# A change to a kernel

A Trainium2 kernel in raw Bass. Each change is traced through the code before it is run; then its result is given, and at the end why.

## The inputs

From the reference program:

~~~python
D_MODEL = 1024
BATCH = 1
SEQ = 512
DEPTH = 2
D_MIX = D_MODEL
CHUNK = 128
A_GROUPS = 4
A_WIDTH = D_MIX // 4
A_HEAD = A_WIDTH // A_GROUPS
B_GROUPS = 4
B_WIDTH = D_MIX // 4
CONV_W = 3
C_HEADS = 4
C_WIDTH = D_MIX // 2
C_HEAD = C_WIDTH // C_HEADS
ROPE_BASE = 10000.0
D_PROJ = 2 * A_WIDTH + 3 * B_WIDTH + 4 * C_WIDTH
D_FF = 2816
MACARON = 0.5
EPS = 1e-6
N_EVEN = (DEPTH + 1) // 2
N_ODD = DEPTH // 2
POOL_DIM = D_MODEL // 2
POOL_WINDOWS = (2, 4, 8, 16)
N_POOL_GROUPS = len(POOL_WINDOWS)
POOL_GROUP_DIM = POOL_DIM // N_POOL_GROUPS
MLA_HEADS = 8
QK_NOPE_DIM = 64
QK_ROPE_DIM = 32
QK_DIM = QK_NOPE_DIM + QK_ROPE_DIM
V_HEAD_DIM = 64
Q_LORA_RANK = 256
KV_LORA_RANK = 128
Q_BLOCK = 128
EVEN_IN_DIM = POOL_DIM + Q_LORA_RANK + KV_LORA_RANK + QK_ROPE_DIM
EVEN_MIX_DIM = POOL_DIM + MLA_HEADS * V_HEAD_DIM
LRU_WIDTH = D_MODEL
LRU_HEADS = 4
LRU_HEAD_DIM = LRU_WIDTH // LRU_HEADS
CONV_WIDTH = 4
LRU_C = 8.0
MEM_TOKENS = 256
MEM_HEADS = 4
RMS_EPS = 1e-6
def setup_inputs(seed=0):
    out = dict(first_inputs(seed))
    for name, value in second_inputs(seed + 1).items():
        if name != "x":
            out[name + "_2"] = value
    return out
def setup_inputs(seed=0):
    import zlib
    import numpy as np
    out = dict(_drawn_inputs(seed))
    spreads = {}
    factors = {'ev_norm_2': 4.138,
     'ev_pool_scale_2': 4.693,
     'ev_q_norm_2': 8.0,
     'ev_kv_norm_2': 8.0,
     'od_norm_2': 4.72,
     'od_b_rgate_2': 8.0,
     'od_b_igate_2': 8.0,
     'xa_norm_x_2': 8.0,
     'xa_norm_mem_2': 8.0,
     'ffn_norm_2': 3.138,
     'final_norm_2': 2.792}
    for name, (base, spread) in spreads.items():
        noise = np.random.default_rng([zlib.crc32(name.encode()), seed]).standard_normal(out[name].shape)
        drawn = base * np.exp(spread * noise) if base else spread * noise
        out[name] = __import__('jax').numpy.asarray(drawn.astype(out[name].dtype))
    for name, factor in factors.items():
        out[name] = (out[name] * factor).astype(out[name].dtype)
    return out
~~~

## The kernel

This version passes the check below. Parts that the changes do not touch are left out, as marked.

~~~python
from contextlib import ExitStack
import numpy as np
import concourse.bass as bass
from concourse import mybir
F32 = mybir.dt.float32
F32R = mybir.dt.float32r
I32 = mybir.dt.int32
ALU = mybir.AluOpType
ACT = mybir.ActivationFunctionType
AX = mybir.AxisListType
P = 128
SEQ = 512
D = 1024
# ... lines 14 to 22 left out
MEM = 256
NEG = -1e30
Y_ORDER = (2, 0, 1, 4, 5, 3, 6, 7)
ALL_Y = tuple(range(KD))
C_HEADS = 4
MLA_HEADS = 8
NOPE = 64
ROPE = 32
QK = NOPE + ROPE
XH = 4
LRU_HEADS = 4
LRU_C = 8.0
X_UNITS = [(kind, n, j) for pair in range(2) for kind, per in (("xq", 2), ("xk", 2), ("xv", 4))
           for n in (range(2 * pair, 2 * pair + 2) if per == 2 else (pair,)) for j in range(per)]
X_EARLY = 3
M3_UNITS = [("m3x", t) for t in range(5)] + [("m3w", 0), ("m3x", 5), ("m3x", 6), ("m3w", 1), ("m3x", 7), ("m3w", 2),
                                              ("m3g", 0), ("m3g", 1), ("m3w", 3)] + [("m3g", t) for t in range(2, 8)]
M1_UNITS = (0, 1, 2, 3, 20, 21, 22, 5, 6, 7, 23, 9, 10, 11, 24, 13, 14, 15, 25, 17, 18, 19)
F_STAGE = (0, 2, 3, 5, 8, 11)
M1_STAGE = (1, 4)
M2_STAGE = 6
XA_STAGE = (7, 10)
M3_STAGE = 9
IN_PARTS = (1, 2, 3, 4, 5, 8, 11)
# ... lines 47 to 53 stand in the diff
    if i in F_STAGE:
        return [U["down", F_STAGE.index(i), 2, m] for m in range(KD)]
    if i in M1_STAGE:
        return [U["o1", M1_STAGE.index(i), m] for m in range(KD)]
    if i in XA_STAGE:
        return [U["xo", XA_STAGE.index(i), m] for m in range(KD)]
    return [U["o3", m] for m in range(KD)]
def column_plan():
    layer = {}
    at = 0
    for name, n in (("ffn1", 8), ("mix", 8), ("ffn2", 8), ("next", 8), ("next_too", 8), ("vnorm", 2), ("conv", 6),
                    ("gn", 4)):
        layer[name] = at
        at += n
    layer["all"] = at
    rest = {}
    at = 0
    for name, n in (("first", 8), ("final1", 8), ("qn", 2), ("kvn", 1), ("pool", 4), ("od", 8),
                    ("cw", 32), ("cb", 8), ("br", 8), ("bi", 8), ("lam", 8), ("xax", 16), ("xam", 16),
                    ("ffn", 16), ("final2", 8), ("freq", 1), ("sign", 1)):
        rest[name] = at
        at += n
    rest["all"] = at
    return layer, rest
LCOL, RCOL = column_plan()
def unit_order():
    out = []
    def ffn(f):
        for c in range(3):
            for m in range(*F_RUNS[c]):
                out.extend([("gate", f, m), ("up", f, m)])
# ... lines 85 to 104 left out
    ffn(5)
    return {key: n for n, key in enumerate(out)}
U = unit_order()
NU = len(U)
BY_VECTOR = {U["gate", 0, 0], U["up", 0, 0], U["gate", 0, 1]} | {U[key] for key in M3_UNITS[2:]} | {
    U[kind, a, n, j] for kind, n, j in X_UNITS for a in range(2) if kind != "xq"}
def sevens(f):
    out = []
    for c in range(3):
        out += [("tile", m) for m in range(max(F_RUNS[c][0], PLAIN[f]), F_RUNS[c][1])]
        if c < 2:
            out += [("down", c, j) for j in range(KD // 2)]
    return out
SEQS = [sevens(f) for f in range(6)]
def rows(f, s):
    item = SEQS[f][s]
    if item[0] == "tile":
        return U["up", f, item[1]], U["gate", f, item[1]]
    return U["down", f, item[1], 2 * item[2]], U["down", f, item[1], 2 * item[2] + 1]
def block_tiles(f, s):
    item = SEQS[f][s]
    return KD // 2 if item[0] == "tile" else (F_PARTS[item[1]][1] - F_PARTS[item[1]][0]) // 2
# ... lines 127 to 133 stand in the diff
        return ("seven", f, s, 7 if row == 2 else 2)
    return ("used", u)
SQUARES_IN_BANK = tuple(i for i in range(11) if i != M2_STAGE)
BEHIND = {residual_units(i)[0] + m: ("gx" if i in SQUARES_IN_BANK else "acc", i, m - 3) for i in range(12) if i != M2_STAGE
          for m in range(X_EARLY + 1, KD if i == F_STAGE[5] else KD + 2)}
def low_part(u):
    return ("lo_by_vector" if u in BY_VECTOR else "lo", u)
SHARED = {
    "f_vector": "s13 s13_lo s2 s4 s24_lo c1 c22 turned_parts turned_lo part_sum turned_h",
    "f_scalar": "s13_hi s24_hi snap1 snap5 snap6 gained turned_hi hh turned_h_hi turned_h_hi_first",
    "f_pool": "silu_scaled hidden turned_h_lo turned_h_lo_first part_pool",
    "m1_vector": "ga ws rot_table gsum gsq centred diagonal col_rstd vsum vbias z0 ginv vn hinv ret_n ret_g y1h y1 rot_c rot_s rot_in rope gg sm "
                 "sg ret qx state rsq_lo gbias gm cg cg2 z cv cvR cy",
    "m1_scalar": "gelu csq groot hroot vtok ktok silu1 rsq rsq_hi",
    "m1_tensor": "hvar vdone kturn kv1 score1 inner gturn gmix",
    "m2_vector": "acc2 angle rope_table Rn c rk rk_s rk_c rk_turned cadd kv_rstd cn q_rstd latent pads pooled ub win "
                 "knope_odd pool_in pool_lo rot_a rot_b rot_q x_scaled",
    "m2_scalar": "sq2 sin Rn_root csq2 kvroot qroot ch pooled_hi knope V pool_hi qnope",
    "m2_tensor": "fsum kvsum qsum kv_up q_up pool_up",
    "attend_vector": "mask2 mx2_raw mx2 recip2 pn2 y2",
    "attend_scalar": "exp2 pt2 y2h",
    "attend_tensor": "score2 turn2 pv2",
# ... lines 156 to 177 left out
    def at(self, name, *event):
        return self.handle(SEMAPHORE.get(name, name)), self.known[(name, *event)] if self.known else 1
class Memory:
# ... lines 181 to 202 left out
        self.bank = [ctx.enter_context(nc.psum_tensor(f"bank{n}", [P, 512], F32)) for n in range(4)]
        self.banks56, self.banks47 = (ctx.enter_context(nc.psum_tensor(name, [P, 1024], F32)) for name in ("banks56", "banks47"))
# ... lines 205 to 264 left out
    def memory_tiles(self, a):
        outer = self.stack
        with ExitStack() as st:
# ... lines 268 to 275 left out
            out |= self.group(f"xa{a}", [
                ("pr0", NB * MEM, F32), ("pr1", NB * MEM, F32), ("pth", 2 * SEQ, F32R), ("ptl", 2 * SEQ, F32R),
                ("Rm", MEM, F32), ("mx0", NB, F32), ("mx1", NB, F32), ("sums0", NB, F32), ("sums1", NB, F32),
                ("rows", 4 * NB, F32)])
# ... lines 280 to 299 left out
def hidden_tile(M, T, m):
    if m >= PAIRED:
        k = m - PAIRED
# ... lines 303 to 310 left out
def hidden_cols(m):
    return HALF if m < PAIRED and m % 2 == 0 else SEQ
# ... lines 313 to 326 left out
    name, at = {6: ("xax", 0), 7: ("ffn", 0), 8: ("od", 0), 9: ("xax", 8), 10: ("ffn", 8), 11: ("final2", 0)}[i]
    return lambda m: M.rc(name, at + m)
CHUNK_DECAY = [(1.0 - 2.0 ** (-5 - h)) ** P for h in range(C_HEADS)]
ROW_AT = [P * i * (i + 1) // 2 for i in range(NB + 1)]
WIDE = [(i + 1) * P for i in range(NB)]
# ... lines 332 to 341 left out
def score_part(bank, i, a=0, b=None):
    at = SCORE_AT[i][1]
    return bank[SCORE_AT[i][0]][:, at + a:at + (WIDE[i] if b is None else b)]
def tensor_program(pe, S, M):
    bank = M.bank
# ... lines 347 to 358 left out
        hi, lo = M.whi[u % SLOTS], M.wlo[u % SLOTS]
# ... lines 360 to 372 left out
        hi, lo = M.whi[u % SLOTS], M.wlo[u % SLOTS]
# ... lines 374 to 393 left out
        lo = M.wlo[U[key] % SLOTS]
# ... lines 395 to 402 left out
        hi, lo = M.whi[u % SLOTS], M.wlo[u % SLOTS]
# ... lines 404 to 414 left out
    def norm(i):
        if i in IN_PARTS:
            b = claim(7, "root", i)
# ... lines 418 to 423 left out
        total(("root", i), M.acc[:, :]).then_inc(*S.tick("sum", i))
# ... lines 425 to 456 left out
        hi, lo = M.whi[u % SLOTS], M.wlo[u % SLOTS]
# ... lines 458 to 475 left out
    def ffn(f):
# ... lines 477 to 481 left out
        def plain(m):
            project(("gate", f, m), next_bank("silu", f, m)[:, :], i if m == 0 else None)
            b = next_bank("t", f, m)
            high(("up", f, m), b[:, :])
            if m == 0:
                norm(i)
            low(("up", f, m), b[:, :])
# ... lines 489 to 501 left out
        def operands(s):
            item = SEQS[f][s]
# ... lines 504 to 511 left out
        def pairs_of(c):
            return range(F_PARTS[c][0] // 2, F_PARTS[c][1] // 2)
        def fourth(s):
            x, u = bank[BANK["x7", f, s]], rows(f, s)[1]
# ... lines 516 to 518 left out
        def sixth(s, x, arrive=None):
            pe.wait_ge(*S.at("s24_hi", f, s))
            pe.wait_ge(*S.at("snap1", f, s))
            product(6, s, (seq(T[f"sh{s % 2}"], 1), seq(T[f"sl{s % 2}"], 1)), ("s24_lo", f, s), x[:, 0:HALF], False, arrive)
        def seven(s):
            item, (u1, u2) = SEQS[f][s], rows(f, s)
# ... lines 525 to 527 left out
            if item[0] == "tile":
                x_read, y_read = ("silu", f, item[1]), ("t", f, item[1])
                if s == 0:
                    arrive[5] = [("turned_lo", f, k) for k in range(4)]
            else:
                x_read, y_read = ("part_sum", f, item[1], 2 * item[2] + 1), ("part_sum", f, item[1], 2 * item[2])
                if item[2] == 0:
                    ps = pairs_of(item[1])
                    arrive = {1: [("hidden", f, 2 * p) for p in ps], 5: [("turned_h_lo_first", f, p) for p in ps],
                              2: [("hidden", f, 2 * p + 1) for p in ps], 6: [("turned_h_lo", f, p) for p in ps]}
# ... lines 538 to 541 left out
            pe.wait_ge(*S.at("s13_hi", f, s))
            product(5, s, (seq(M.whi[second], 0), seq(M.wlo[second], 0)), ("s13_lo", f, s), y[:, HALF:], True, arrive.get(5))
# ... lines 544 to 551 left out
            product(3, s, (seq(sh, 2), seq(sl, 2)), ("s24_lo", f, s), y[:, HALF:], False)
            pe.wait_ge(*S.at("snap6", f, s))
            product(7, s, (seq(M.whi[second], 1), seq(M.wlo[second], 1)), ("s13_lo", f, s), x[:, 0:HALF], False)
        if f == 0:
            a, b = next_bank("silu", 0, 0), next_bank("t", 0, 0)
            high(("gate", 0, 0), a[:, :], [("gx", i - 1, k) for k in range(KD)])
            high(("up", 0, 0), b[:, :])
            low(("gate", 0, 0), a[:, :])
            low(("up", 0, 0), b[:, :])
            norm(i)
        for m in range(0 if f else 1, PLAIN[f]):
            plain(m)
        for s in range(len(SEQS[f])):
            seven(s)
        ks = range(*F_PARTS[2])
        pairs, arrive = [hidden_tile(M, T, k) for k in ks], [("hidden", f, k) for k in ks]
        banks = []
        for m in range(X_EARLY):
            banks.append(next_bank("xs", i, m))
            part(("down", f, 2, m), banks[m][:, :], pairs, range(0, 6), True, False, arrive if m == 0 else None)
            if m == 0:
                fourth(len(SEQS[f]) - 1)
# ... lines 574 to 679 left out
    def mixer2():
# ... lines 681 to 686 left out
        sums = claim(6, "Rn_root")
        pe.matmul(sums[:, :], M.ones[:, :], M.R[:, :], start=True, stop=False)
        pe.matmul(sums[:, :], M.epsilons[:, :], M.acc[:, :], start=False, stop=True).then_inc(*S.tick("fsum"))
# ... lines 690 to 762 left out
        def begin(m):
            b = claim(BANK["xs", M2_STAGE, m], "xs", M2_STAGE, m)
            part(("o2", m), b[:, :], pairs, (0, 1, 4, 5, 2), True, False, arrive if m == 0 else None)
# ... lines 766 to 804 left out
        begin(0)
        turn(6, (2,))
        begin(1)
        turn(7)
        pool(3)
        begin(2)
# ... lines 811 to 818 left out
    def memory(a):
        i, T = XA_STAGE[a], M.xa[a]
        mp = [(seq(T["mh"], k, MEM), seq(T["ml"], k, MEM)) for k in range(KD)]
        def token_norm():
            b = claim(7, "root", i)
# ... lines 824 to 935 left out
        def begin(m):
            banks.append(next_bank("xs", i, m))
            part(("xo", a, m), banks[m][:, :], pairs, range(0, 4), True, False, arrive if m == 0 else None)
        begin(0)
        begin(1)
        attend(2)
        turn(3)
        begin(2)
# ... lines 944 to 1013 left out
def scalar_program(act, S, M, T_in):
    bank = M.bank
    def split_hi(u):
        if u >= NU:
            return
        r = u % SLOTS
        act.wait_ge(*S.at(f"loaded{r}", u))
        if u >= SLOTS:
            act.wait_ge(*S.at(*freed(u - SLOTS)))
        act.activation(M.whi[r][:, :], M.raw[r][:, :], ACT.Copy).then_inc(*S.tick("hi", u))
    def ahead(key):
        split_hi(U[key] + AHEAD)
    def root(i):
        act.wait_ge(*S.at("sum", i))
        act.wait_ge(*(S.at("rstd", i - 1) if i else S.at("acc", -1, KD - 1)))
        act.activation(M.sd[:, :], bank[7][:, :], ACT.Sqrt, bias=EPS, scale=1.0 / D).then_inc(*S.tick("root", i))
    def take_gain(f, p):
        if p:
            act.wait_ge(*S.at("turned_parts", f, p - 1))
        act.activation(bank[4][:, 0:HALF], of_half(M.x, 1, 2 * p), ACT.Copy,
                       scale=gain_after(M, F_STAGE[f] - 1)(2 * p)).then_inc(*S.tick("gained", f, p))
    def turn_hi(f, p):
        act.wait_ge(*S.at("turned_parts", f, p))
        for n in range(2):
            act.activation(seq(M.f[f]["th"], 2 * p + n), bank[5 + n][:, :], ACT.Copy, scale=-1.0 if n else 1.0).then_inc(
                *S.tick("turned_hi", f, p))
    def residual(i, keys):
        per, gain = len(keys) // KD, gain_after(M, i)
        if i == M3_STAGE - 1:
            act.wait_ge(*S.at("hidden", 4, KF - 1))
            act.dma_start(M.m3["pos"][:, :], T_in["pos"]).then_inc(*S.tick("pos3", by=16))
        if i == M2_STAGE - 1:
            act.wait_ge(*S.at("hidden", 3, KF - 1))
            act.dma_start(M.m2["rsin"][:, :].bitcast(I32), T_in["pos"]).then_inc(*S.tick("pos2", by=16))
        for m in range(KD):
# ... lines 1049 to 1051 left out
            if i == M3_STAGE - 1 and m == 2:
                act.wait_ge(*S.at("lam", "ready"))
                act.activation(M.m3["lt"][:, 0:8], M.m3["lt"][:, 0:8], ACT.Exp, scale=-1.0).then_inc(*S.tick("lam_exp"))
# ... lines 1055 to 1062 left out
            if i == F_STAGE[5] and m == KD - 1:
                for t in range(2):
                    act.activation(seq(M.x, t), seq(M.x, t), ACT.Copy, scale=M.rc("final2", t)).then_inc(*S.tick("xgain", t))
# ... lines 1066 to 1069 left out
            if i < F_STAGE[5]:
                act.activation(seq(M.gxh, m), seq(M.x, m), ACT.Copy, scale=gain(m)).then_inc(*S.tick("gxh", i, m))
# ... lines 1072 to 1074 left out
            if i == M2_STAGE - 1:
                act.wait_ge(*S.at("acc2", m - 1))
                act.activation(M.sd[:, :], seq(M.x, m), ACT.Square, scale=M.rc("final1", m)).then_inc(*S.tick("sq2", m))
# ... lines 1078 to 1081 left out
    def fresh():
# ... lines 1083 to 1085 left out
        for m in range(KD):
            act.wait_ge(*S.at(f"x_tile{m}"))
            act.activation(seq(M.gxh, m), seq(M.x, m), ACT.Copy, scale=M.rc("first", m)).then_inc(
                *S.tick("gxh_act", m))
            if m == 1:
                split_hi(0)
        split_hi(1)
# ... lines 1093 to 1096 left out
    def ffn(f):
        i, T = F_STAGE[f], M.f[f]
        def silu(m):
            act.wait_ge(*S.at("a", f, m))
            if m:
                act.wait_ge(*S.at("t", f, m - 1))
            act.activation(T["s"][:, :], x_bank(bank, f, m)[:, :], ACT.Silu).then_inc(*S.tick("silu", f, m))
        def hidden_hi(m):
            act.wait_ge(*S.at("t", f, m))
            if m % 2 == 0 and 0 < m < PLAIN[f] - 1:
                act.wait_ge(*S.at("used", U["up", f, PLAIN[f] - 1]))
            act.activation(hidden_tile(M, T, m)[0], T["u"][:, m % 2 * SEQ:m % 2 * SEQ + hidden_cols(m)], ACT.Copy).then_inc(
                *S.tick("hh", f, m))
        def turned_hidden_hi(m):
            p = m // 2
            hi = turned_tile(T, p)[0]
            if m == F_PARTS[0][1]:
                return
            if m % 2 == 0 or m - 1 == F_PARTS[0][1]:
                act.wait_ge(*S.at("turned_h", f, p, 0))
                act.activation(hi[:, 0:HALF], M.xsd[:, 0:HALF], ACT.Copy).then_inc(*S.tick("turned_h_hi_first", f, p))
            if m % 2 == 0:
                return
            act.wait_ge(*S.at("turned_h", f, p))
            act.activation(hi[:, HALF:], M.xsd[:, HALF:], ACT.Copy).then_inc(*S.tick("turned_h_hi", f, p))
        def s13_hi(s):
            u = rows(f, s)[1]
            cols = block_tiles(f, s) * P
            act.wait_ge(*S.at("s2", f, s))
            act.wait_ge(*S.at(*freed(u - SLOTS)))
            act.activation(both(M.whi[u % SLOTS][:, :], cols), both(M.banks47[:, :], cols), ACT.Copy).then_inc(
                *S.tick("s13_hi", f, s))
        def s24_hi(s):
            cols = block_tiles(f, s) * P
            act.wait_ge(*S.at("s4", f, s))
            act.wait_ge(*(S.at("seven", f, s - 2, 3) if s >= 2 else S.at("turned_lo", f, 3)))
            act.activation(both(T[f"sh{s % 2}"][:, SEQ:], cols), both(M.banks56[:, :], cols), ACT.Copy).then_inc(
                *S.tick("s24_hi", f, s))
        def m22_hi(s):
            u = rows(f, s)[1]
            act.wait_ge(*S.at(f"loaded{u % SLOTS}", u))
            act.wait_ge(*(S.at("seven", f, s - 2, 4) if s >= 2 else S.at("turned_lo", f, 3)))
            act.activation(seq(T[f"sh{s % 2}"], 0), seq(M.raw[u % SLOTS], 1), ACT.Copy).then_inc(*S.tick("hi", u))
        def snap(n, s):
            item = SEQS[f][s]
            src = bank[BANK["y7", f, s]][:, HALF:] if n == 5 else bank[BANK["x7", f, s]][:, 0:HALF]
            out = M.acc[:, 0:HALF] if n == 5 else of_half(M.sq, n // 6)
            scale = 1.0 if item[0] == "tile" else -F_SCALE[f] if n == 5 else F_SCALE[f]
            act.wait_ge(*S.at("seven", f, s, n))
            if s:
                before = SEQS[f][s - 1]
                if before[0] == "tile":
                    act.wait_ge(*S.at("c22" if n == 5 else "c1", f, s - 1))
# ... lines 1150 to 1155 stand in the diff
            split_hi(U["down", f, 2, 0] if after is None else rows(f, after)[0])
            if turned_late(f, s - 1):
                turned_hidden_hi(turned_late(f, s - 1))
            snap(1, s)
            if SEQS[f][s][0] == "down":
                snap(5, s)
            if after is None:
                split_hi(U["down", f, 2, 1])
            else:
                s13_hi(after)
            if SEQS[f][s][0] == "tile":
                snap(5, s)
            if after is not None:
                s24_hi(after)
                m22_hi(after)
            if before[0] == "tile":
                silu(before[1])
            snap(6, s)
            if before[0] == "tile":
# ... lines 1175 to 1193 stand in the diff
            ahead(("gate", f, 0))
            root(i)
            ahead(("up", f, 0))
            take_gain(0, 0)
            for p in range(4):
                turn_hi(0, p)
                if p < 3:
                    take_gain(0, p + 1)
                if p % 2 == 0:
                    silu(p // 2)
                    ahead(("gate", f, p // 2 + 1))
                else:
                    hidden_hi(p // 2)
# ... lines 1207 to 1213 stand in the diff
        ahead(("down", f, 2, 1))
        hidden_hi(KF - 1)
        residual(i, [None, None] + [("down", f, 2, m) for m in range(2, KD)])
    def mixer1(l):
        i, T = M1_STAGE[l], M.m1[l]
        act.wait_ge(*S.at("gx", i - 1, KD - 1))
        for t, src in ((T["ct"], T_in["cos"]), (T["sn"], T_in["sin"]), (T["dk"], T_in["decay"]),
                       (T["ws"], T_in["ws"][l]), (T["bs"], T_in["bs"][l])):
            act.dma_start(t[:, :], src).then_inc(*S.tick("tables", l, by=16))
        ahead(("m1v", l, 0))
        ahead(("m1v", l, 1))
        root(i)
        ahead(("m1v", l, 2))
        ahead(("m1v", l, 3))
        ahead(("m1", l, 0))
        for n in range(NB):
            act.wait_ge(*S.at("vbias", l, n))
            for h in range(C_HEADS):
                act.activation(seq(T["vtok"], n * C_HEADS + h, P), seq(bank[BANK["vtok", l, n]], h, P), ACT.Identity,
                               bias=T["vcols"][:, 6 * NB + n * C_HEADS + h:6 * NB + n * C_HEADS + h + 1],
                               scale=T["vcols"][:, NB + n:NB + n + 1]).then_inc(*S.tick("vtok", l, n))
        ahead(("m1", l, 1))
# ... lines 1236 to 1247 left out
        act.activation(T["gcols"][:, 4 * NB:], T["gcols"][:, 4 * NB:], ACT.Sqrt, bias=EPS, scale=1.0 / 64).then_inc(
# ... lines 1249 to 1251 left out
        def head_root(h):
# ... lines 1253 to 1255 left out
            act.activation(T["inv"][:, :], bank[6 if h == C_HEADS - 1 else 4][:, :], ACT.Sqrt, bias=EPS,
                           scale=1.0 / P).then_inc(*S.tick("hroot", l, h))
        for h in range(C_HEADS):
# ... lines 1259 to 1268 left out
            act.activation(T["ktok"][:, :], bank[6][:, 0:3 * P], ACT.Copy, scale=T["dk"][:, 8 * P + h:8 * P + h + 1]).then_inc(
# ... lines 1270 to 1285 left out
    def mixer2():
# ... lines 1287 to 1292 left out
        act.activation(M.sq[:, :], bank[6][:, :], ACT.Sqrt, bias=EPS * EPS, scale=1.0 / D).then_inc(*S.tick("Rn_root"))
        root(M2_STAGE)
# ... lines 1295 to 1302 left out
        act.activation(seq(T["Q"], 0), bank[7][:, :], ACT.Sqrt, bias=EPS, scale=1.0 / P).then_inc(*S.tick("kvroot"))
# ... lines 1304 to 1307 left out
        act.activation(seq(T["Q"], 1), bank[7][:, :], ACT.Sqrt, bias=EPS, scale=0.5 / P).then_inc(*S.tick("qroot"))
# ... lines 1309 to 1324 left out
        def pool_hi(j):
            act.wait_ge(*(S.at("pool_up", j) if j < 3 else S.at("used", U[("poolw",)])))
            act.activation(seq(T["yh"], j), bank[p_bank(j)][:, :], ACT.Copy, scale=M.rc("pool", j)).then_inc(
# ... lines 1328 to 1330 left out
        for half in range(2):
# ... lines 1332 to 1334 left out
            for e in range(4):
                h, b, rows = half * 4 + e, bank[q_bank(half, 2 + e // 2)], slice(e % 2 * 64, e % 2 * 64 + 64)
                if e % 2 == 0:
                    act.wait_ge(*S.at("q_up", half, 2) if e == 0 else S.at("used", U[("qup", half)]))
                act.activation(T["Q"][0:64, h * SEQ:(h + 1) * SEQ], b[rows, :], ACT.Copy).then_inc(
                    *S.tick("qnope", half, e))
        scale = QK ** -0.5
        def exponential(h, i):
            n = h % 2
            act.wait_ge(*S.at("mx2", h, i // 3))
            act.activation(T[f"pr{n}"][:, ROW_AT[i]:ROW_AT[i] + WIDE[i]], score_part(bank, i), ACT.Exp,
                           bias=T[f"mx{n}"][:, i:i + 1], scale=scale, accum_out=T[f"sums{n}"][:, i:i + 1]).then_inc(
# ... lines 1347 to 1391 left out
    def memory(a):
# ... lines 1393 to 1413 left out
        def exponentials(h):
# ... lines 1415 to 1418 left out
            for s in range(2):
                act.wait_ge(*S.at("mx3", a, h, s))
                for e in range(2):
                    n = 2 * s + e
                    act.activation(seq(T[f"pr{x}"], n, MEM), seq(bank[4 + s], e, MEM), ACT.Exp,
                                   bias=T[f"mx{x}"][:, n:n + 1], scale=T["rows"][:, 2 * NB + n:2 * NB + n + 1],
                                   accum_out=T[f"sums{x}"][:, n:n + 1]).then_inc(*S.tick("exp3", a, h, n))
        def normalise(h):
            act.wait_ge(*S.at("recip3", a, h))
            for n in range(NB):
                rows = seq(T[f"pr{h % 2}"], n, MEM)
                act.activation(rows, rows, ACT.Copy, scale=T[f"sums{h % 2}"][:, n:n + 1]).then_inc(
# ... lines 1431 to 1444 left out
        act.activation(T["Rm"][:, :], bank[6][:, 0:MEM], ACT.Sqrt, bias=EPS, scale=1.0 / D).then_inc(*S.tick("mroot", a))
# ... lines 1446 to 1448 left out
        act.activation(T["rows"][:, 0:NB], bank[7][:, 0:NB], ACT.Sqrt, bias=EPS, scale=1.0 / D).then_inc(*S.tick("root", i))
# ... lines 1450 to 1510 left out
    def mixer3():
        T = M.m3
        def first_tap(t):
            act.wait_ge(*S.at("xp", t))
            act.wait_ge(*S.at("xp0", t % 2))
            act.activation(seq(T["xc"], t), T[f"xp{t % 2}"][:, 1:1 + SEQ], ACT.Identity, bias=M.rc("cb", t),
                           scale=M.rc("cw", t)).then_inc(*S.tick("cv3_first", t))
# ... lines 1518 to 1533 left out
        def decays(h):
# ... lines 1535 to 1538 left out
            act.activation(T["aa"][:, :], T["rr"][:, :], ACT.Exp, scale=-1.0).then_inc(*S.tick("decayed", h))
# ... lines 1540 to 1553 left out
        root(M3_STAGE)
# ... lines 1555 to 1628 left out
    for half in range(2):
# ... lines 1630 to 1636 left out
        act.activation(M.sd[:, n], bank[(7, 4)[half]][:, n], ACT.Sqrt, bias=EPS, scale=1.0 / D).then_inc(
# ... lines 1638 to 1652 left out
def bank_plan():
    ring, out = Ring(), {}
    def ffn(f):
        for m in range(PLAIN[f]):
            out["a", f, m], out["u", f, m] = ring.many(2)
        for s in range(len(SEQS[f])):
# ... lines 1659 to 1710 left out
def x_bank(bank, f, m):
    return bank[BANK["a", f, m] if m < PLAIN[f] else BANK["x7", f, SEQS[f].index(("tile", m))]]
def y_bank(bank, f, m):
    return bank[BANK["u", f, m] if m < PLAIN[f] else BANK["y7", f, SEQS[f].index(("tile", m))]]
# ... lines 1715 to 1720 left out
def vector_program(dve, S, M):
    bank = M.bank
    def at_bank(*key):
        return bank[BANK[key]]
    def rstd(i):
        dve.wait_ge(*S.at("root", i))
# ... lines 1727 to 1824 left out
        hi, lo = ([seq(M.f[f][name], 2 * p + n) for n in range(2)] for name in ("th", "tl"))
# ... lines 1826 to 1829 left out
    def residual(i, last, scale):
# ... lines 1831 to 1834 left out
        if i == M2_STAGE - 1:
            dve.wait_ge(*S.at("hidden", 3, KF - 1))
            dve.memset(M.R[:, :], 0.0).then_inc(*S.tick("acc2", -1))
        for m in range(KD - 1 if i == F_STAGE[5] else KD):
# ... lines 1839 to 1858 left out
            dve.scalar_tensor_tensor(seq(M.x, m), at_bank("xs", i, m)[:, :], scale, seq(M.x, m), ALU.mult,
# ... lines 1860 to 1888 left out
    def fresh():
# ... lines 1890 to 1894 left out
        unit_lo(("gate", 0, 0))
        unit_lo(("up", 0, 0))
# ... lines 1897 to 1902 left out
        unit_lo(("gate", 0, 1))
    def ffn(f):
        i, T = F_STAGE[f], M.f[f]
        def sums(s):
            u1, u2 = rows(f, s)
            cols, at = block_tiles(f, s) * P, u2 % SLOTS * UNIT
            m11, m12, m21 = (M.raw[u % SLOTS][:, n * SEQ:n * SEQ + cols] for u, n in ((u1, 0), (u1, 1), (u2, 0)))
            for u in (u1, u2):
                dve.wait_ge(*S.at(f"loaded{u % SLOTS}", u))
            dve.wait_ge(*(S.at("s13_lo", f, s - 1) if s else S.at("turned_lo", f, 3)))
            dve.tensor_tensor(both(M.banks47[:, :], cols), both(M.raws[:, at + SEQ:at + 3 * SEQ], cols),
                              m21[:, None, :].to_broadcast([P, 2, cols]), ALU.add).then_inc(*S.tick("s13", f, s))
            dve.wait_ge(*S.at("s13", f, s))
            if s:
                dve.wait_ge(*S.at("s24_lo", f, s - 1))
            dve.tensor_tensor(bank[5][:, 0:cols], bank[4][:, 0:cols], m11, ALU.add).then_inc(*S.tick("s2", f, s))
            dve.wait_ge(*S.at("s2", f, s))
            dve.tensor_tensor(bank[6][:, 0:cols], bank[5][:, 0:cols], m12, ALU.add).then_inc(*S.tick("s4", f, s))
        def s13_lo(s):
            r, cols = rows(f, s)[1] % SLOTS, block_tiles(f, s) * P
            dve.wait_ge(*S.at("s13_hi", f, s))
            dve.tensor_tensor(both(M.wlo[r][:, :], cols), both(M.banks47[:, :], cols),
                              both(M.whi[r][:, :].bitcast(F32), cols), ALU.subtract).then_inc(*S.tick("s13_lo", f, s))
        def s24_lo(s):
            cols = block_tiles(f, s) * P
            dve.wait_ge(*S.at("s24_hi", f, s))
            dve.tensor_tensor(both(T[f"sl{s % 2}"][:, SEQ:], cols), both(M.banks56[:, :], cols),
                              both(T[f"sh{s % 2}"][:, SEQ:].bitcast(F32), cols), ALU.subtract).then_inc(*S.tick("s24_lo", f, s))
        def c22(s):
            item, x = SEQS[f][s], at_bank("x7", f, s)
# ... lines 1933 to 1941 left out
        def second_row(s):
            _, c, j = SEQS[f][s]
# ... lines 1944 to 1950 left out
        def first_row(s):
            item, y = SEQS[f][s], at_bank("y7", f, s)
            dve.wait_ge(*S.at("seven", f, s, 3))
            if item[0] == "tile":
                dve.wait_ge(*S.at("snap6", f, s))
                dve.tensor_tensor(y[:, :], y[:, :], M.sq[:, :], ALU.add).then_inc(*S.tick("c1", f, s))
                return
            m = 2 * item[2]
            dve.wait_ge(*S.at("part_pool", f, item[1], m))
            dve.scalar_tensor_tensor(seq(M.x, m), y[:, :], F_SCALE[f], seq(M.x, m), ALU.mult, ALU.add).then_inc(
                *S.tick("part_sum", f, item[1], m))
        def gate(m):
            if m < PLAIN[f]:
                dve.wait_ge(*used("gate", f, m))
            else:
                s = SEQS[f].index(("tile", m))
                dve.wait_ge(*S.at("seven", f, s, 4))
                dve.wait_ge(*S.at("c22", f, s))
            if m == 0:
                dve.wait_ge(*S.at("rstd", i))
            x = x_bank(bank, f, m)
            dve.scalar_tensor_tensor(x[:, :], x[:, :], 1.0 if m < PLAIN[f] else -1.0, M.R[:, :],
                                     ALU.mult, ALU.mult).then_inc(*S.tick("a", f, m))
        def hidden(m):
            u = seq(T["u"], m % 2)
            if m < PLAIN[f]:
                dve.wait_ge(*used("up", f, m))
            else:
                dve.wait_ge(*S.at("c1", f, SEQS[f].index(("tile", m))))
            dve.wait_ge(*S.at("silu_scaled", f, m))
            if m > 1:
                dve.wait_ge(*S.at("hidden", f, m - 2))
                if m - 2 < PAIRED:
                    dve.wait_ge(*S.at("turned_h", f, m // 2 - 1))
            dve.tensor_tensor(u, y_bank(bank, f, m)[:, :], T["s"][:, :], ALU.mult).then_inc(*S.tick("t", f, m))
        def turn_hidden(m):
            p, parts = m // 2, [seq(M.xsd, n, HALF) for n in range(4)]
            dve.wait_ge(*S.at("t", f, m))
            h11, h12, h21, h22 = (seq(T["u"], n, HALF) for n in range(4))
            if m % 2 == 0:
                if p:
                    dve.wait_ge(*S.at("turned_h_lo", f, p - 1))
                dve.tensor_tensor(parts[0], h11, h12, ALU.subtract).then_inc(*S.tick("turned_h", f, p, 0))
                return
            dve.wait_ge(*S.at("turned_h", f, p, 0))
            dve.scalar_tensor_tensor(parts[2], h22, -1.0, parts[0], ALU.mult, ALU.subtract).then_inc(
                *S.tick("turned_h", f, p, 2))
            dve.tensor_tensor(parts[1], h22, h12, ALU.subtract).then_inc(*S.tick("turned_h", f, p, 1))
            dve.wait_ge(*S.at("turned_h", f, p, 2))
            dve.scalar_tensor_tensor(parts[3], parts[2], -1.0, h21, ALU.mult, ALU.subtract).then_inc(*S.tick("turned_h", f, p))
        def begin(late):
            sums(0)
            s13_lo(0)
            hidden(late)
            turn_hidden(late)
            s24_lo(0)
        def step(s):
            after = s + 1 < len(SEQS[f])
            before = SEQS[f][s - 1] if s else ("tile", PLAIN[f] - 1)
            if s:
                c22(s - 1)
            if turned_late(f, s - 1):
                turn_hidden(turned_late(f, s - 1))
            if after:
                sums(s + 1)
                s13_lo(s + 1)
            if before[0] == "tile":
                gate(before[1])
            else:
                second_row(s - 1)
            if after:
                s24_lo(s + 1)
            if before[0] == "tile":
                hidden(before[1])
                if before[1] < PAIRED and turned_late(f, s) != before[1]:
                    turn_hidden(before[1])
# ... lines 2027 to 2033 stand in the diff
                turn_parts(0, p)
                if p % 2 == 0:
                    gate(p // 2)
                else:
# ... lines 2038 to 2046 stand in the diff
        hidden(KF - 1)
        residual(i, lambda m: ("down", f, 2, m), F_SCALE[f])
    def mixer1(l):
        i, T = M1_STAGE[l], M.m1[l]
        def split(src, tile):
            dve.tensor_scalar(seq(T["yh"], tile), src, 1.0, None, ALU.mult).then_inc(*S.tick("y1h", l, tile))
            dve.wait_ge(*S.at("y1h", l, tile))
            dve.tensor_tensor(seq(T["yl"], tile), src, seq(T["yh"], tile).bitcast(F32), ALU.subtract).then_inc(
                *S.tick("y1", l, tile))
        def gate_groups(rows):
            return rows.rearrange("p (g d) -> p g d", d=64)
        def gate_cols(n, at):
            return T["gcols"][:, at + 2 * NB * n:at + 2 * NB * (n + 1)]
        def centre(n):
            turned = gate_groups(bank[6 + n][:, :])
            dve.wait_ge(*S.at("gturn", l, n))
            dve.reduce_sum(gate_cols(n, 0), turned, AX.X).then_inc(*S.tick("gsum", l, n))
            dve.wait_ge(*S.at("gsum", l, n))
            dve.scalar_tensor_tensor(turned, gate_cols(n, 0)[:, :, None].to_broadcast([P, 2 * NB, 64]), -1.0 / 64, turned,
                                     ALU.mult, ALU.add).then_inc(*S.tick("centred", l, n))
        dve.wait_ge(*S.at("masks", "causal"))
        dve.memset(T["z"][:, 0:2], 0.0).then_inc(*S.tick("z0", l))
# ... lines 2069 to 2077 left out
        for n in range(NB):
            sums, bias = (T["vcols"][:, c + n * C_HEADS:c + (n + 1) * C_HEADS] for c in (2 * NB, 6 * NB))
            dve.wait_ge(*(S.at("vdone", l, n) if n < NB - 1 else used("m1v", l, 3)))
            dve.reduce_sum(sums, at_bank("vtok", l, n)[:, :].rearrange("p (h d) -> p h d", d=P), AX.X).then_inc(
                *S.tick("vsum", l, n))
            dve.wait_ge(*S.at("vsum", l, n))
            dve.tensor_scalar(bias, sums, T["vcols"][:, NB + n:NB + n + 1], -1.0 / P, ALU.mult, ALU.mult).then_inc(
# ... lines 2085 to 2225 left out
    def mixer2():
# ... lines 2227 to 2326 left out
        scale = QK ** -0.5
        def maxima(h):
# ... lines 2329 to 2342 left out
            dve.tensor_scalar(mx[:, 3:4], mx[:, 3:4], -scale, None, ALU.mult).then_inc(*S.tick("mx2", h, 1))
# ... lines 2344 to 2350 left out
            dve.tensor_scalar(mx[:, 0:3], mx[:, 0:3], -scale, None, ALU.mult).then_inc(*S.tick("mx2", h, 0))
        def normalise(h):
            n = h % 2
            dve.wait_ge(*S.at("exp2", h, 1))
            dve.reciprocal(T[f"sums{n}"][:, :], T[f"sums{n}"][:, :]).then_inc(*S.tick("recip2", h))
            dve.wait_ge(*S.at("recip2", h))
            for i in SCORE_ORDER:
                rows = T[f"pr{h % 2}"][:, ROW_AT[i]:ROW_AT[i] + WIDE[i]]
                dve.tensor_scalar(rows, rows, T[f"sums{n}"][:, i:i + 1], None, ALU.mult).then_inc(*S.tick("pn2", h, i))
# ... lines 2360 to 2405 left out
    def memory(a):
        i, T = XA_STAGE[a], M.xa[a]
        scale = (D // XH) ** -0.5
# ... lines 2409 to 2421 left out
        def row_scales():
            rows = T["rows"]
            dve.wait_ge(*S.at("root", i))
            dve.reciprocal(rows[:, NB:2 * NB], rows[:, 0:NB]).then_inc(*S.tick("rstd", i))
            dve.wait_ge(*S.at("rstd", i))
            dve.tensor_scalar(rows[:, 2 * NB:3 * NB], rows[:, NB:2 * NB], scale, None, ALU.mult).then_inc(
                *S.tick("row_scale", a, 0))
            dve.tensor_scalar(rows[:, 3 * NB:4 * NB], rows[:, NB:2 * NB], -scale, None, ALU.mult).then_inc(
                *S.tick("row_scale", a))
        def lo(name, key, out, hi, width, hi_event):
            dve.wait_ge(*S.at(*hi_event))
            dve.tensor_tensor(out, at_bank(*key)[:, 0:width], hi.bitcast(F32), ALU.subtract).then_inc(*S.tick(*name))
# ... lines 2434 to 2451 left out
        def maxima(h):
            mx = T[f"mx{h % 2}"]
            dve.wait_ge(*S.at("row_scale", a))
            for s in range(2):
# ... lines 2456 to 2460 left out
                dve.tensor_tensor(mx[:, c], mx[:, c], T["rows"][:, 3 * NB + 2 * s:3 * NB + 2 * s + 2], ALU.mult).then_inc(
                    *S.tick("mx3", a, h, s))
        def sums(h):
            dve.wait_ge(*S.at("exp3", a, h, NB - 1))
            dve.reciprocal(T[f"sums{h % 2}"][:, :], T[f"sums{h % 2}"][:, :]).then_inc(*S.tick("recip3", a, h))
        def normalise(h):
            dve.wait_ge(*S.at("recip3", a, h))
            for n in range(NB):
                rows = seq(T[f"pr{h % 2}"], n, MEM)
                dve.tensor_scalar(rows, rows, T[f"sums{h % 2}"][:, n:n + 1], None, ALU.mult).then_inc(
# ... lines 2471 to 2490 left out
        sums(0)
        unit_lo(("xv", a, 0, 3))
        maxima(1)
        sums(1)
# ... lines 2495 to 2515 left out
        sums(2)
        unit_lo(("xv", a, 1, 3))
        maxima(3)
        sums(3)
# ... lines 2520 to 2718 left out
def pool_program(pool, S, M):
# ... lines 2720 to 2732 left out
    def lo(u):
        r = u % SLOTS
        if u in BY_VECTOR:
            return
        pool.wait_ge(*S.at("hi", u))
        if u in BEHIND:
            pool.wait_ge(*S.at(*BEHIND[u]))
        if u in SEVEN and SEVEN[u][0] == 2:
            _, f, s = SEVEN[u]
            T = M.f[f]
            pool.tensor_tensor(seq(T[f"sl{s % 2}"], 0), seq(M.raw[r], 1), seq(T[f"sh{s % 2}"], 0).bitcast(F32),
                               ALU.subtract).then_inc(*S.tick("lo", u))
            return
        pool.tensor_tensor(M.wlo[r][:, :], M.raw[r][:, :], M.whi[r][:, :].bitcast(F32), ALU.subtract).then_inc(
            *S.tick("lo", u))
    def ffn(f):
        T = M.f[f]
        def scale(m):
            pool.wait_ge(*S.at("silu", f, m))
            pool.tensor_tensor(T["s"][:, :], T["s"][:, :], M.R[:, :], ALU.mult).then_inc(*S.tick("silu_scaled", f, m))
        def hidden_lo(m):
            hi, lo = hidden_tile(M, T, m)
            pool.wait_ge(*S.at("hh", f, m))
            pool.tensor_tensor(lo, T["u"][:, m % 2 * SEQ:m % 2 * SEQ + hidden_cols(m)], hi.bitcast(F32),
                               ALU.subtract).then_inc(*S.tick("hidden", f, m))
        def turned_hidden_lo(m):
            p = m // 2
            hi, lo = turned_tile(T, p)
            if m == F_PARTS[0][1]:
                return
            if m % 2 == 0 or m - 1 == F_PARTS[0][1]:
                pool.wait_ge(*S.at("turned_h_hi_first", f, p))
                pool.tensor_tensor(lo[:, 0:HALF], M.xsd[:, 0:HALF], hi[:, 0:HALF].bitcast(F32), ALU.subtract).then_inc(
                    *S.tick("turned_h_lo_first", f, p))
            if m % 2 == 0:
                return
            pool.wait_ge(*S.at("turned_h_hi", f, p))
            pool.tensor_tensor(lo[:, HALF:], M.xsd[:, HALF:], hi[:, HALF:].bitcast(F32), ALU.subtract).then_inc(
                *S.tick("turned_h_lo", f, p))
        def part(s, n, m, out, term):
            pool.wait_ge(*S.at(f"snap{n}", f, s))
            if SEQS[f][s][1]:
                pool.wait_ge(*S.at("part_sum", f, 0, m))
            pool.tensor_tensor(out, out, term, ALU.add).then_inc(*S.tick("part_pool", f, SEQS[f][s][1], m))
        def plain(m):
# ... lines 2778 to 2784 stand in the diff
                lo(U["gate", f, m + 2])
                hidden_lo(m)
                turned_hidden_lo(m)
                lo(U["up", f, m + 2])
            else:
                for u in rows(f, 0):
                    lo(u)
                hidden_lo(m)
                turned_hidden_lo(m)
        for s, item in enumerate(SEQS[f]):
            before = SEQS[f][s - 1] if s else ("tile", PLAIN[f] - 1)
            second = None
            if s + 1 < len(SEQS[f]):
                first, second = rows(f, s + 1)
                pool.wait_ge(*S.at("s13", f, s + 1))
                lo(first)
            else:
                lo(U["down", f, 2, 0])
# ... lines 2803 to 2809 stand in the diff
                part(s, 5, m + 1, of_half(M.x, 1, m + 1), M.acc[:, 0:HALF])
                part(s, 6, m, seq(M.x, m), M.sq[:, :])
            if second is not None:
                lo(second)
            if before[0] == "tile":
                hidden_lo(before[1])
                if before[1] < PAIRED and turned_late(f, s) != before[1]:
                    turned_hidden_lo(before[1])
        lo(U["down", f, 2, 2])
        scale(KF - 1)
        lo(U["down", f, 2, 3])
        hidden_lo(KF - 1)
        for m in range(4, KD):
            lo(U["down", f, 2, m])
    for key, u in U.items():
        if key[0] == "gate" and key[2] == 0:
            ffn(key[1])
        elif key[0] not in ("gate", "up", "down"):
            lo(u)
    pool.wait_ge(*S.at("rows12"))
    for m in range(2):
        pool.wait_ge(*S.at("xgain", m))
# ... lines 2832 to 2870 left out
        S, M = Signals(nc, ctx, known), Memory(nc, ctx)
# ... lines 2872 to 2880 left out
def tail_units(w):
    tiles, out = w.reshape(KF, P, -1), []
    for c, (a, b) in enumerate(F_PARTS):
# ... lines 2884 to 2891 left out
def ffn_units(pairs, w, plain):
    out = []
    blocked = pairs.reshape(-1, P, KD, P)[:, :, list(BLOCKED)].reshape(pairs.shape)
    pairs = np.concatenate([pairs[:2 * plain], blocked[2 * plain:]])
# ... lines 2896 to 2898 left out
def stream(i):
# ... lines 2900 to 2903 left out
    for l in range(DEPTH):
        out += ffn_units(pairs(i["ffn1_w_gate"][l], i["ffn1_w_up"][l]), i["ffn1_w_down"][l], PLAIN[2 * l])
# ... lines 2906 to 2915 left out
        out += ffn_units(pairs(i["ffn2_w_gate"][l], i["ffn2_w_up"][l]), i["ffn2_w_down"][l], PLAIN[2 * l + 1])
# ... lines 2917 to 2924 left out
    plain, rotary, swapped = q[..., 0:64], q[..., 64:96], np.concatenate([q[..., 80:96], q[..., 64:80]], -1)
    q_units = []
    for h in (0, 4):
        t = [a.reshape(2, P, P) for a in (rotary[:, :, h:h + 4], swapped[:, :, h:h + 4],
                                          plain[:, :, h:h + 2], plain[:, :, h + 2:h + 4])]
# ... lines 2930 to 2939 left out
    def ffn(l):
        w = i["ffn_w_gate_up_2"][l]
        return ffn_units(pairs(w[:, 0:D_FF], w[:, D_FF:]), i["ffn_w_down_2"][l], PLAIN[4 + l])
# ... lines 2943 to 2960 left out
    at = np.arange(P)
# ... lines 2962 to 3005 left out
~~~

## The check

Each version is built for the chip and then run in the instruction-level simulator with its race detector on. The run must end, and the outputs must be finite and agree with the reference within bounds. A version can fail by a data race, a semaphore race, a deadlock, NaN or inf, wrong values, a read of memory that it has not written, or a refusal by the build. The simulator fills memory that was never written with NaN and refuses most reads of bytes that still belong to an earlier tile. The race detector takes semaphore waits and drains, with what follows from them, as order. Queue order serves between TensorE's matmuls and transposes, except in the row-tile case below; on another engine it does not order a compute instruction's write after an earlier compute instruction's read, whatever the distance. It also counts as data races, when nothing orders them, two engines on one PSUM bank and 32-partition quadrant, reads included; two matmuls from different row tiles of one tiling mode into one bank and quadrant; and two Pool instructions in which different Q7 cores both read or both write the same 16 partitions, the cores being counted from each operand's start partition. A wait on an engine's compute instruction covers its earlier compute instructions. Most reads of SBUF or PSUM bytes last written under another tensor's name are refused, padding included.

## Change 1, to the kernel above

~~~diff
--- before.py
+++ after.py
@@ -47,7 +47,7 @@
 F_SCALE = (0.5, 0.5, 0.5, 0.5, 1.0, 1.0)
 F_PARTS = ((0, 8), (8, 14), (14, 22))
 F_RUNS = ((0, 9), (9, 15), (15, 22))
-PLAIN = (4, 2, 2, 2, 2, 2)
+PLAIN = (4, 1, 1, 1, 1, 1)
 BLOCKED = (0, 2, 4, 6, 1, 3, 5, 7)
 PAIRED = F_PARTS[2][0]
 def residual_units(i):
@@ -127,7 +127,7 @@
 SEVEN = {u: (2 - (u == rows(f, s)[0]), f, s) for f in range(6) for s in range(len(SEQS[f])) for u in rows(f, s)}
 def turned_late(f, s):
     m = (SEQS[f][s - 1] if s else ("tile", PLAIN[f] - 1))[1] if s >= 0 and (not s or SEQS[f][s - 1][0] == "tile") else 0
-    return m if m % 2 and m < PAIRED and m + 1 not in (F_PARTS[0][1], F_PARTS[1][1]) else 0
+    return m if m % 2 and m < PAIRED and m + 1 not in (F_PARTS[0][1], F_PARTS[1][1]) else None
 def freed(u):
     if u in SEVEN:
         row, f, s = SEVEN[u]
@@ -1150,6 +1150,17 @@
                 else:
                     act.wait_ge(*S.at("part_pool", f, before[1], 2 * before[2] + (n == 5)))
             act.activation(out, src, ACT.Copy, scale=scale).then_inc(*S.tick(f"snap{n}", f, s))
+        def first_step():
+            snap(1, 0)
+            split_hi(rows(f, 1)[0])
+            snap(5, 0)
+            snap(6, 0)
+            silu(0)
+            s13_hi(1)
+            s24_hi(1)
+            m22_hi(1)
+            hidden_hi(0)
+            turned_hidden_hi(0)
         def step(s):
             after = s + 1 if s + 1 < len(SEQS[f]) else None
             before = SEQS[f][s - 1] if s else ("tile", PLAIN[f] - 1)
@@ -1175,19 +1186,18 @@
                 hidden_hi(before[1])
                 if before[1] < PAIRED and turned_late(f, s) != before[1]:
                     turned_hidden_hi(before[1])
-        def tile(m):
-            ahead(("gate", f, m))
-            ahead(("up", f, m))
         def begin(late):
-            split_hi(rows(f, 0)[0])
-            silu(late)
+            if f == 0:
+                split_hi(rows(f, 0)[0])
+                silu(late)
             s13_hi(0)
             s24_hi(0)
             m22_hi(0)
-            hidden_hi(late)
-            turned_hidden_hi(late)
+            if f == 0:
+                hidden_hi(late)
+                turned_hidden_hi(late)
         if f:
-            tile(0)
+            split_hi(rows(f, 0)[0])
             turn_hi(f, 3)
             root(i)
         else:
@@ -1207,7 +1217,9 @@
                     turned_hidden_hi(p // 2)
                     ahead(("up", f, p // 2 + 1))
         begin(PLAIN[f] - 2)
-        for s in range(len(SEQS[f])):
+        if f:
+            first_step()
+        for s in range(1 if f else 0, len(SEQS[f])):
             step(s)
         ahead(("down", f, 2, 0))
         silu(KF - 1)
@@ -2027,7 +2039,18 @@
             first_row(s)
         if f:
             turn_lo(f, 3)
+            dve.wait_ge(*S.at("root", i))
+            sums(0)
+            s13_lo(0)
+            s24_lo(0)
             rstd(i)
+            gate(0)
+            sums(1)
+            hidden(0)
+            s13_lo(1)
+            s24_lo(1)
+            turn_hidden(0)
+            first_row(0)
         else:
             rstd(i)
             for p in range(4):
@@ -2038,9 +2061,9 @@
                     hidden(p // 2)
                     turn_hidden(p // 2)
                 turn_lo(0, p)
-        gate(PLAIN[f] - 2)
-        begin(PLAIN[f] - 2)
-        for s in range(len(SEQS[f])):
+            gate(PLAIN[f] - 2)
+            begin(PLAIN[f] - 2)
+        for s in range(1 if f else 0, len(SEQS[f])):
             step(s)
         c22(len(SEQS[f]) - 1)
         gate(KF - 1)
@@ -2778,7 +2801,12 @@
             lo(U["gate", f, m])
             lo(U["up", f, m])
         plain(0)
-        plain(1)
+        if f:
+            for u in rows(f, 0):
+                lo(u)
+            scale(0)
+        else:
+            plain(1)
         for m in range(PLAIN[f] - 1):
             scale(m)
             if m + 2 < PLAIN[f]:
@@ -2803,7 +2831,7 @@
                 lo(U["down", f, 2, 1])
             if turned_late(f, s - 1):
                 turned_hidden_lo(turned_late(f, s - 1))
-            if before[0] == "tile":
+            if before[0] == "tile" and before[1]:
                 scale(before[1])
             if item[0] == "down":
                 m = 2 * item[2]
~~~

### Trace

1. The diff, in order.
 - `PLAIN` becomes 1 for f = 1..5. It feeds `SEQS`, the bank plan and `ffn_units`.
 - `turned_late` returns None instead of 0.
 - Scalar gains `first_step` (banks x7/y7, `M.sq`, `M.acc`, `sh`, `whi`).
 - Scalar `tile` goes; `begin` runs silu and hidden only for f = 0; `split_hi(rows(f, 0)[0])` replaces two `ahead` calls.
 - The scalar step loop starts at 1 for f > 0.
 - Vector gets a preamble for f > 0 (banks 4 to 7, `M.R`, `T["u"]`, `M.xsd`); its `begin` stays for f = 0 only, and its loop also starts at 1.
 - Pool: `plain(1)` becomes the two row `lo` calls plus `scale(0)`; the later `scale` skips tile 0.

2. `PLAIN` and the sequences. For f = 1, run 0 was tiles 2..8 and is now 1..8, so step 0 is tile 1 with `rows(f,0) = (up 1, gate 1)`. With the stage's first unit at b: gate 0 = b, up 0 = b+1, u2 = b+2, u1 = b+3; step 1 has b+4 and b+5. `unit_order` uses `F_RUNS`, not `PLAIN`, so indices stay. The host passes `PLAIN[...]` to `ffn_units`, which blocks `pairs[2 * plain:]`, so tile 1 arrives blocked. The adjacency used by `M.raws[:, at + SEQ:at + 3 * SEQ]` keeps its parity, since gate units still start at b plus an even number. Each tile still draws two banks if the left-out seven branch draws two as `many(2)` does; that branch is not printed.

3. `turned_late` as None. Step 0 at f > 0: m = 0, so None. Pool asks `turned_late(f, s) != before[1]`: None != 0 is true, so `turned_hidden_lo(0)` runs; with the old 0 it would have been skipped. The truth tests `if turned_late(f, s - 1)` treat None as 0. At s = 1, m = 1, 2 is not in (8, 14), so 1 is returned: tile 1 is deferred to step 2 on all three engines. For f = 0 `before[1]` is at least 3, so nothing changes.

4. Who makes each high part once? After the first two units, `ahead(("gate", f, 0))` and `ahead(("up", f, 0))` used to split b+2 and b+3 (fresh code splits 0 and 1, then `ahead(gate 0)` while tile 1 follows, so AHEAD is 2). Now b+2 is a Strassen row 2, whose `hi` tick is `m22_hi(0)`, and b+3 is ticked by `split_hi(rows(f, 0)[0])`. b and b+1 come from the previous stage's last `ahead` calls. b+5 is split in `first_step`, b+4 ticked by `m22_hi(1)`; step(1) takes `rows(f, 2)`. No unit is doubled or missed.

5. Pool trip for f > 0. `plain(0)` lowers b and b+1; `lo(b+3)`, `lo(b+2)`, `scale(0)`; `range(PLAIN[f] - 1)` is empty. At s = 0 it waits `s13(f, 1)`, lowers b+5, then skips `scale(before[1])` as 0 is false, lowers b+4, runs `hidden_lo(0)` and `turned_hidden_lo(0)`. At s = 1 it scales tile 1. Each of `silu_scaled`, `hidden`, `turned_h_lo_first` ticks once for tile 0.

6. Could the engines lock? Scalar: `turn_hi(f, 3)`, root, `s13_hi(0)`, `s24_hi(0)`, `m22_hi(0)`, `snap(1,0)`, `split_hi(b+5)`, `snap(5,0)`, `snap(6,0)`, `silu(0)`, `s13_hi(1)`, and on.
 - Vector: `sums(0)`, `s13_lo(0)`, `s24_lo(0)`, `rstd`, `gate(0)`, `sums(1)`, `hidden(0)`.
 - `snap(6,0)` needs seven-product 6 of step 0, which needs `s24_lo(0)`, `snap1` and the pool's low parts. The pool issues `lo(b+2)` before it blocks on `silu(0)`, and its `hi` comes from `m22_hi(0)`, ahead of the snaps. No loop.
 - `hidden(0)` needs `scale(0)`, hence `silu(0)`, hence `gate(0)`, which Vector issues earlier. `s13_hi(1)` needs `s2(f,1)` from `sums(1)`, also issued before `hidden(0)`. `first_row(0)` needs `snap6`, before silu on Scalar. No loop.
 - `step(1)` opens on Vector with `c22(0)`. If that follows the fourth product of step 0, the Tensor engine runs it inside a later seven, whose operands `s13_lo(1)`, `s24_lo(1)` are already in the preamble; the exact place is left out.

7. Does moving `sums(0)` forward collide with bank 7? `norm(i)` writes bank 7 on TensorE and `root` reads it on ScalarE; `sums(0)` writes banks 4 and 7 through `banks47`. The Trainium skill's PSUM page calls two engines in one bank and quadrant an error. The added `dve.wait_ge(*S.at("root", i))` stands before `sums(0)`, and root waits for `sum`. Banks 5 and 6 were last read in turning; `sums(0)` waits `turned_lo(f, 3)`. Bank 4's `gained` reader is Vector's own turning, covered by the same wait. Closed.

8. Between `sums(0)` and `sums(1)`: `s13_lo(0)` waits `s13_hi(0)`, and `sums(1)` waits `s13_lo(0)` before banks 4/7 and `s24_lo(0)` before bank 5. Scalar's reads are thus done. Same-engine hazards on Vector carry semaphores: the DVE page says the drain does not make a read after write safe, and `gate(0)` waits `rstd`, `turn_hidden(0)` waits `t`.

9. `snap(1,0)` and `snap(6,0)` write `M.sq`, `snap(5,0)` `M.acc`, with no `c1` wait at s = 0. `M.acc` was read by the `total` matmul in `norm(i)`, before product 5 on the same queue. Older uses of `M.sq` by Vector and Pool lie before the events that `snap(1,0)` follows (`turned_lo`, the low parts), as far as shown. At step 1, `snap(1,1)` and `snap(6,1)` wait `c1(f,0)`, which `first_row(0)` ticks, and `snap(5,1)` waits `c22(f,0)`.

10. Are sh, hidden and turned tiles written too early? `s24_hi(0)` no longer follows `silu(0)`; it follows `s4(0)`, hence `sum` on TensorE, while `low(up 0)` may still run. In the kernel before, `s24_hi(0)` followed only gate 0, with the second plain tile still running on the same operands, so sh did not share plain's operand bytes. `hidden_hi(0)` now comes after step 0's products, which is later than before. `M.xsd[0:256]` is written after `rstd` has read `M.sd`, ordered through `gate`.

11. `T["u"]`: `hidden(1)` fills the other half; `hidden(2)` waits `hidden(0)` and `turned_h(0)`, the latter completed by `turn_hidden(1)` in step 2, before `hidden(2)`. Step 2 calls `turn_hidden(1)` first, then `hidden(2)`. Closed. `T["s"]`: `silu(1)` waits `t(f,0)`.

12. Slots: `split_hi(b+5)` precedes `snap(5,0)`; the earlier step code split the next row even before `snap(1)`, at the same unit distance, so `freed` asks no later product. The loader is not printed; `sums(1)` needs b+4 and b+5, no farther ahead of use than before.

13. Weighing: the riskiest new access is `sums(0)` writing bank 7 before `rstd`; the new `root` wait closes it. The None in `turned_late` is the other delicate point, and it gives tile 0 its turned low part. Counts and order hold in the printed lines; the bank plan and the loader remain unseen. The forecast is that the version will pass.

Verdict before the run: it passes the check (chance of passing: 77 in 100).

### Result

The version passed the check. It also gave the right result on a Trainium2 chip.

## Why change 1 passed

A near version failed with a data race:

~~~text
PsumBankConflict: PSUM bank conflict (core 0): DVE WRITE(banks47) and the earlier PE WRITE(banks47) both use PSUM bank 7, partitions 0-31, and nothing orders them: the earlier instruction is PE instruction #3461 and engine DVE is only synchronized with PE instructions through #3419.
Prior Instruction I-8071 :  PE Matmult out=[dt.float32@banks47_set+512:[[1024, 128], [1, 512]]] in=[dt.float32r@sum_lo_set:[[512, 128], [1, 512]], dt.float32r@rounded_ones_set:[[128, 128], [1, 128]]] start_tensor_calc=False stop_tensor_calc=True tile_size=(128, 128) tile_position=(0, 0)  update:S[sum]++1
[cut]
~~~

From that version to this one:

~~~diff
--- before.py
+++ after.py
@@ -2040,4 +2040,5 @@
         if f:
             turn_lo(f, 3)
+            dve.wait_ge(*S.at("root", i))
             sums(0)
             s13_lo(0)
~~~

The change moves `sums(0)` for f > 0 ahead of `rstd(i)`. Its first instruction writes `M.banks47`, so it writes bank 7. In the same stretch `norm(i)` has TensorE sum into bank 7 (every stage with f > 0 is in `IN_PARTS`, so the branch that opens with `b = claim(7, "root", i)` runs; its matmuls are in lines left out), and Scalar's `root(i)` reads `bank[7]` into `M.sd`.

The line that keeps this right is `dve.wait_ge(*S.at("root", i))` before `sums(0)`. `root(i)` itself begins with `act.wait_ge(*S.at("sum", i))`, so the wait covers both the matmul's write and Scalar's read.

The near version lacks only that line. Its message names a DVE write of `banks47` against PE instruction #3461, a matmul into the upper half of `banks47` that ticks `S[sum]`, with DVE synchronized only through #3419. The waits inside `sums(0)` at s = 0, on the two loads and on `turned_lo`, did not reach that matmul. The DVE instruction has no printed id, but it is in `sums(0)`: the missing wait cures it, the `rstd(i)` that follows waits for `root` itself, and between the two places only `sums(0)` writes `banks47`.

The PSUM page of the Trainium skill gives the rule: two engines on one bank and quadrant must be ordered by a semaphore, since the hardware does not arbitrate.

The trace in hindsight. The forecast was right. Step 7 decided it: it names bank 7, the TensorE write, Scalar's read and the added wait, and the near version's message confirms the clash of that TensorE write with a Vector write. Three details are false. The first is in step 10: "`s24_hi(0)` followed only gate 0". The old `begin` had `silu(late)` with `late = PLAIN[f] - 2`, which is 0, and `s13_hi(0)` before it; at f > 0 the old Vector `begin` ran after `rstd(i)` and `gate(0)`, so `s24_hi(0)`, waiting `s4`, also followed `sum` through `root`. The step's conclusion about the shared operands does not fall with it, since after `sum` TensorE still had the second plain tile to run. The second is also in step 10: `hidden_hi(0)` does not come after all of step 0's products. The printed waits put it behind product 6 and what precedes that on TensorE, while product 7 itself waits for `snap6`. The third is in step 9: "`M.acc` was read by the `total` matmul in `norm(i)`". All stages with f > 0 are in `IN_PARTS`, and the message shows that the matmul that ticks `sum` there reads `sum_lo_set` and `rounded_ones_set`, so the order on `M.acc` rests on lines that are not printed. Steps 2, 6, 9 and 12 leaned on the unprinted bank plan, seven order and loader.

To carry over. When a PSUM write is moved ahead of the instruction whose wait used to order it, list the banks it covers, including both halves of a two-bank tensor, and check that a wait still covers the last TensorE write and the last reader of each.
